# A change to a kernel

A Trainium2 kernel in raw Bass. Each change is traced through the code before it is run; then its result is given, and at the end why.

## The inputs

From the reference program:

~~~python
D_MODEL = 1024
BATCH = 1
SEQ = 1024
DEPTH = 2
ML_HEADS = 4
ML_DK = 64
ML_DV = 128
ML_CHUNK = 64
CONV_K = 4
GLA_HEADS = 4
GLA_DK = 64
GLA_DV = 128
GLA_CHUNK = 64
GLA_LOWRANK = 16
GLA_TAU = 16.0
ML_QK_W = ML_HEADS * ML_DK
ML_V_W = ML_HEADS * ML_DV
GLA_QK_W = GLA_HEADS * GLA_DK
GLA_V_W = GLA_HEADS * GLA_DV
AB_SPLITS = (2 * ML_QK_W, ML_V_W, ML_V_W, ML_HEADS, ML_HEADS, GLA_QK_W, GLA_QK_W, GLA_V_W, GLA_V_W, GLA_LOWRANK)
AB_IN = sum(AB_SPLITS)
AB_OUT = ML_V_W + GLA_V_W
SWA_Q_HEADS = 16
SWA_KV_HEADS = 2
SWA_HEAD_DIM = 64
SWA_GROUP = SWA_Q_HEADS // SWA_KV_HEADS
WINDOW = 128
ROT_DIM = SWA_HEAD_DIM // 4
ROPE_THETA = 500000.0
QKV_W = (SWA_Q_HEADS + 2 * SWA_KV_HEADS) * SWA_HEAD_DIM
N_GROUPS = 4
EXPERTS_PER_GROUP = 8
N_EXPERTS = N_GROUPS * EXPERTS_PER_GROUP
TOP_K = 2
D_FF_EXPERT = 512
MOE_BLOCK = 128
EPS = 1e-6
kernel_name = "hybrid_mlstm_gla_swa_hmoe"
F32 = jnp.float32
~~~

The reference program's inputs, by name, type and shape:

~~~text
x: float32 [1, 1024, 1024]
positions: int32 [1, 1024]
mix_norm: float32 [2, 1024]
ffn_norm: float32 [2, 1024]
final_norm: float32 [1024]
ab_w_in: float32 [1, 1024, 3096]
ab_conv_w: float32 [1, 4, 512]
ab_conv_b: float32 [1, 512]
ml_igate_b: float32 [1, 4]
ml_fgate_b: float32 [1, 4]
ml_head_norm: float32 [1, 512]
gla_w_lr_up: float32 [1, 16, 256]
gla_gate_b: float32 [1, 256]
gla_head_norm: float32 [1, 512]
ab_w_out: float32 [1, 1024, 1024]
swa_w_qkv: float32 [1, 1024, 1280]
swa_b_qkv: float32 [1, 1280]
swa_sinks: float32 [1, 16]
swa_w_o: float32 [1, 1024, 1024]
swa_b_o: float32 [1, 1024]
router_group_w: float32 [2, 1024, 4]
router_group_b: float32 [2, 4]
router_expert_w: float32 [2, 1024, 32]
router_expert_b: float32 [2, 32]
expert_w_gate: float32 [2, 32, 1024, 512]
expert_w_up: float32 [2, 32, 1024, 512]
expert_w_down: float32 [2, 32, 512, 1024]
~~~

## The kernel

This version passes the check below. Parts that the changes do not touch are left out, as marked.

~~~python
from contextlib import ExitStack
import concourse.bass as bass
from concourse import mybir
F32 = mybir.dt.float32
F32R = mybir.dt.float32r
I32 = mybir.dt.int32
U32 = mybir.dt.uint32
ALU = mybir.AluOpType
ACT = mybir.ActivationFunctionType
AX = mybir.AxisListType
ds = bass.ds
P = 128
BANK = 512
EPS = 1e-6
NEG = -1e30
ML_HEADS, GLA_HEADS, DK, DV = 4, 4, 64, 128
CONV_K = 4
LOWRANK = 16
GLA_CHUNK = 64
GLA_TAU = 16.0
Q_HEADS, KV_HEADS, HEAD_DIM, WINDOW = 16, 2, 64, 128
# ... lines 22 to 24 left out
N_EXPERTS = N_GROUPS * PER_GROUP
def bc(ap, axis, n):
    a = ap.unsqueeze(axis)
    shape = list(a.shape)
    shape[axis] = n
# ... lines 30 to 53 left out
TABLE = LEVELS * N_EXPERTS
UNUSED = 4096
FAR = 99.0
class Routing:
    def __init__(self, mem):
        self.hot, self.top = mem.sb("hot", [P, 2, 2, N_EXPERTS]), mem.sb("top", [P, 2, 8])
        self.rows_u, self.rows_y = mem.sb("rows_u", [P, TABLE], I32), mem.sb("rows_y", [P, TABLE], I32)
# ... lines 61 to 123 left out
def enter_tokens(mm, R, entered):
    for k in range(2):
        last = mm(entered, R.slot_hot[:, k], R.block_hot[:, k].rearrange("p l n -> p (l n)"), start=(k == 0), stop=(k == 1))
    return last
def take_entries(v, R, t, entered):
    if t == 0:
        return v.tensor_copy(R.made, entered)
    return v.tensor_tensor(R.made, R.made, entered, ALU.add)
def take_levels(v, dve, c, R, counted):
    full = R.flags[:, 0:LEVELS]
    v.tensor_reduce(R.g_top, counted, AX.X, ALU.max)
# ... lines 135 to 140 left out
def make_tables(v, dve, R):
    v.tensor_scalar(R.none, R.made, 0.0, float(UNUSED + 1), ALU.is_equal, ALU.mult)
    dve.drain()
    v.scalar_tensor_tensor(R.table, R.made, -1.0, R.none, ALU.add, ALU.add)
    dve.drain()
    v.tensor_copy(R.rows_y[:], R.table)
    dve.drain()
    return v.tensor_scalar(R.rows_u[:], R.rows_y[:], 1, None, ALU.logical_shift_right)
def split_tensor(mem, name, shape):
    return mem.sb(f"{name}_hi", shape, F32R), mem.sb(f"{name}_lo", shape, F32R)
class FirstExpert:
    def __init__(self, mem, layer):
        self.hi_ready = mem.sem(f"first{layer}_hi_ready")
        self.gathered = [mem.sem(f"first{layer}_gathered{j}") for j in range(2)]
    def place(self, nc, layer, keeper):
        with ExitStack() as under:
# ... lines 157 to 164 left out
            self.x_rows = [mem.sb(f"x_rows{j}", [P, 1024]) for j in range(2)]
def experts(nc, keeper, c, A, layer, R, logits, weight, u_rows, y_rows, raw, raw_ready, over, after, ahead):
    E, UNITS, RAW, SPLIT = N_EXPERTS, 12, len(raw), 4
# ... lines 168 to 171 left out
    with ExitStack() as ctx:
# ... lines 173 to 175 left out
        x_rows = two("x_rows", [P, 1024])
        x_hi, x_lo = split_tensor(mem, "x", [P, 8, P])
        split = [(ahead.w_hi[u] if u < 2 else hi, lo) for u, (hi, lo) in enumerate(split)]
        x_rows = ahead.x_rows
# ... lines 180 to 186 left out
        rows_u, rows_y = R.rows_u, R.rows_y
# ... lines 188 to 195 left out
        gathered, scattered = ahead.gathered, [mem.sem(f"scattered{j}") for j in range(2)]
# ... lines 197 to 200 left out
        hi_ready = ahead.hi_ready
# ... lines 202 to 231 left out
        def gpsimd(pool):
            pool.sem_inc(y_free, 1)
            def scatter(e):
                pool.wait_ge(y_copied, e + 2)
                pool.indirect_dma_start(y_rows, bass.IndirectOffsetOnAxis(ap=rows_y[:, e:e + 1], axis=0), y[e % 2][:], None,
                                        bounds_check=2047, oob_is_err=False).then_inc(scattered[e % 2], 16)
            def finish(e):
                pool.wait_ge(scattered[e % 2], 16 * (e // 2) + 16 + 16 * (e % 2))
                pool.sem_inc(y_free, 1)
            def gather(e):
                if e >= 2:
# ... lines 243 to 248 stand in the diff
            pool.indirect_dma_start(y_rows, bass.IndirectOffsetOnAxis(ap=rows_y[:, E - 1:E], axis=0), y[1][:], None,
                                    bounds_check=2047, oob_is_err=False).then_inc(scattered[1], 16)
            gather(2)
            gather(3)
            for e in range(E - 1):
                scatter(e)
                if e == 0:
                    pool.wait_ge(scattered[1], 16)
                    pool.sem_inc(y_free, 1)
                if e + 4 < E:
                    gather(e + 4)
# ... lines 260 to 264 left out
        def tensor(pe):
            pe.sem_inc(unit_done, SPLIT)
            pe.sem_inc(hid_turned_s, 1)
            def turn_x(e, j, pair):
                pe.wait_ge(gathered[j], 16 * pair + 16)
                for k in range(8):
                    last = nc.tensor.transpose(x_turned[:, k], x_rows[j][:, k * P:(k + 1) * P], c["ident"][:])
# ... lines 272 to 310 left out
            pe.wait_ge(gathered[0], 16)
            for half in range(2):
                for k in range(4 * half, 4 * half + 4):
                    last = nc.tensor.transpose(x_turned[:, k], x_rows[0][:, k * P:(k + 1) * P], c["ident"][:])
# ... lines 315 to 337 left out
        def scalar(act):
            def make_hi(unit):
                act.wait_ge(raw_ready[raw_slot(unit)], loaded_count(unit))
                act.wait_ge(unit_done, number(unit) + 1)
                nc.scalar.activation(split[split_slot(unit)][0][:], raw[raw_slot(unit)][:], ACT.Copy).then_inc(hi_ready, 1)
            def x_high(e):
                act.wait_ge(x_turned_s, e + 1)
                nc.scalar.activation(x_hi[:], x_turned[:], ACT.Copy).then_inc(x_hi_s, 1)
# ... lines 346 to 349 left out
            def hid_high(e):
                act.wait_ge(hid_turned_s, e + 2)
                nc.scalar.activation(hid_hi[:], hid_turned[:], ACT.Copy).then_inc(hid_hi_s, 1)
            def copy_y(e, j, down_unit):
                act.wait_ge(unit_done, done_count(down_unit))
                act.wait_ge(y_free, e + 1)
                nc.scalar.activation(y[j][:], y_out[:], ACT.Copy).then_inc(y_copied, 1)
# ... lines 357 to 360 left out
            for half, (turned, done) in enumerate(((first_turned, first_hi), (x_turned_s, x_hi_s))):
                act.wait_ge(turned, 1)
                nc.scalar.activation(x_hi[:, 4 * half:4 * half + 4], x_turned[:, 4 * half:4 * half + 4], ACT.Copy).then_inc(done, 1)
# ... lines 364 to 393 left out
            nc.scalar.activation(last_hi[:], y_out[:], ACT.Copy, scale=w_slot[:] if weighted else 1.0).then_inc(last_hi_made, 1)
# ... lines 395 to 397 left out
        def vector(dve):
# ... lines 399 to 438 left out
            v.tensor_copy(token[:], rows_u[:, E - 1:E])
# ... lines 440 to 467 left out
            with dve.Fori(0, last_pair) as pair:
                for q in range(2):
                    e, u = 2 * pair + 1 + q, 6 * q
                    for ahead in range(4, 7):
                        make_lo((pair, u + ahead))
# ... lines 473 to 512 left out
def experts_over(nc, keeper, c, A, layer, R, u_rows, y_rows):
# ... lines 514 to 517 left out
    with ExitStack() as ctx:
        mem = Memory(nc, ctx, f"over{layer}", keeper)
        mem.sb("first", [P, 3 * 2048])
        x_rows, x_cols = mem.sb("x_rows", [P, 1024]), mem.sb("x_cols", [P, 8, P])
# ... lines 522 to 528 left out
        names = ("weights", "gathered", "x_turned_", "x_cols_", "multiplied", "silued", "hid_", "hid_turned_", "hid_cols_", "y_made", "y_copied", "scattered", "stored", "ended")
# ... lines 530 to 548 left out
        def gpsimd(pool):
            def clear():
                nc.gpsimd.memset(x_rows[:], 0.0)
                pool.sem_inc(s["stored"], 1)
# ... lines 553 to 555 left out
            def body(b, e):
                nc.gpsimd.tensor_copy(idx_u[:], R.rows_u[:, ds(b + E, 1)])
                pool.drain()
                pool.indirect_dma_start(x_rows[:], None, u_rows, bass.IndirectOffsetOnAxis(ap=idx_u[:], axis=0),
                                        bounds_check=1023, oob_is_err=False).then_inc(s["gathered"], 16)
# ... lines 561 to 563 left out
                pool.indirect_dma_start(y_rows, bass.IndirectOffsetOnAxis(ap=idx_y[:], axis=0), y[:], None,
                                        bounds_check=2047, oob_is_err=False).then_inc(s["scattered"], 16)
                pool.wait_ge(s["scattered"], 16 * b + 16)
                pool.sem_inc(s["stored"], 1)
            each_block(pool, body, clear, end)
        def tensor(pe):
            pe.sem_inc(s["y_made"], 1)
            def body(b, e):
                pe.wait_ge(s["gathered"], 16 * b + 16)
                for k in range(8):
                    last = nc.tensor.transpose(x_turned[:, k], x_rows[:, k * P:(k + 1) * P], c["ident"][:])
# ... lines 575 to 592 left out
        def scalar(act):
            def body(b, e):
# ... lines 595 to 597 left out
                act.wait_ge(s["stored"], b + 1)
                nc.scalar.activation(y[:], y_out[:], ACT.Copy).then_inc(s["y_copied"], 1)
# ... lines 600 to 614 left out
def load_first_units(sp, A, layer, raw, raw_ready, slots=range(6)):
    for m, (name, e) in enumerate((("expert_w_gate", 0), ("expert_w_up", 0), ("expert_w_gate", 1))):
        src = A[name][layer, e].rearrange("(p a k) n -> a p k n", p=P, a=2)
        for half in range(2):
            s = 2 * m + half
            if s not in slots:
                continue
            sp.dma_start(raw[s][:].rearrange("p (k n) -> p k n", k=4), src[half]).then_inc(raw_ready[s], 16)
def moe(nc, keeper, c, A, layer, R, logits, weight, u_rows, y_rows, raw, raw_ready, after, ahead):
    with ExitStack() as ctx:
        Memory(nc, ctx, f"ring{layer}").sb("raw", [P, len(raw), 2048])
        over = experts_over(nc, keeper, c, A, layer, R, u_rows, y_rows)
        return experts(nc, keeper, c, A, layer, R, logits, weight, u_rows, y_rows, raw, raw_ready, over, after, ahead)
# ... lines 628 to 712 left out
def layer0(nc, c, A, h, row_loads, const_loads, logits, router, gate_rows, u_rows, R, raw_ring, ring_ready, ahead):
    T, SLOTS, RAW, UNITS = 8, 3, 3, 9
    with ExitStack() as ctx:
        ahead.place(nc, 0, None)
# ... lines 717 to 737 left out
        slots = mem.sb("slots", [P, SLOTS, 1024])
# ... lines 739 to 741 left out
        gain_row, r_cols = mem.sb("gain_row", [P, 1024]), mem.sb("r_cols", [P, 8, P])
# ... lines 743 to 754 left out
        chunks = lambda x: x.rearrange("p (k n) -> p k n", n=P)
# ... lines 756 to 767 left out
        root, scale, square = mem.sb("root", [P, T]), mem.sb("scale", [P, T]), mem.sb("square", [P, DV])
        pairs = [mem.ps(f"pair{j}", [P, 1024]) for j in range(4)]
        bank = lambda n: pairs[n // 2][:, (n % 2) * BANK:(n % 2 + 1) * BANK]
        x_turned = [chunks(pairs[2 + j][:]) for j in range(2)]
        AB, C_, G24, G13 = (bank(n) for n in (4, 5, 6, 7))
        P_, Q_ = bank(2), bank(3)
# ... lines 774 to 776 left out
        counted = bank(1)[:, 0:N_EXPERTS]
        MIXED = T - 2
        out_bank = lambda u, half: Q_ if u < MIXED else (AB, C_)[half]
        sum_bank = lambda u, b: P_ if u < MIXED or (u, b) == (MIXED, 1) else G13 if (u, b) == (T - 1, 0) else G24
        row_bank = lambda u, half: Q_ if (u, half) < (MIXED - 1, 1) else bank(1 - half)
        inter_of = lambda t: pairs[1 if t == 0 else 0][:, 0:720].rearrange("p (h n) -> p h n", h=4)
        U_of = lambda t: pairs[1 if t == 0 else 0][:, 700:700 + 2 * (DV + 1)].rearrange("p (a n) -> p a n", a=2)
        names = ("rows_ready", "consts_ready", "filled", "by_channel_turned", "by_channel_made", "small_ready", "small_split", "rooted", "rows_made", "turned_u",
                 "u_hi_made", "u_lo_made", "small_made", "small_copied", "unit_hi_made", "unit_lo_made", "unit_done", "made", "taken", "gated",
                 "cleared", "if_turned", "if_made", "gates_log", "logf_made", "cum_made", "r_made", "diag_made", "z_made", "z_abs", "z_min", "z_logged",
                 "la_made", "spread_made", "spread_taken", "sums_made", "sums_taken", "m_made", "m_carried", "big_m_made", "last_made", "neg_made", "exp_made",
                 "shift_made", "summed", "activated", "decayed", "states_clear",
                 "scores_even", "scored", "prob_made", "prob_turned", "prob_copied", "att_masked", "k_end_made", "k_turned", "k_rows_made", "k_end_copied",
# ... lines 790 to 796 stand in the diff
        w_in = A["ab_w_in"][0].rearrange("(k p) n -> k p n", p=P)
        w_in_small = A["ab_w_in"][0].rearrange("(k p) n -> p k n", p=P)
        w_out = A["ab_w_out"][0].rearrange("(k p) n -> k p n", p=P)
        x_tiles = A["x"][0].rearrange("(t p) d -> t p d", p=P)
        SLABS, IF0, LR0 = (0, 1544, 1024, 2568, 512, 2056), 1536, 3080
        GATES, VALUES, N, GROUPS = 16, 32, 48, 24
        value = lambda t, mixer, a, b: h[:, t, mixer * BANK + a:mixer * BANK + b]
        span = lambda t: slice(P * t, P * (t + 1))
        place = lambda i: (i + 5) % UNITS
        taken_after = lambda n: n if n <= GATES else n - (VALUES - GATES)
        with nc.Block() as block:
            @block.sync
            def _(sp):
# ... lines 810 to 839 left out
                def load_gates(t):
                    sp.dma_start(slots[:, t % SLOTS], gate_rows[t * P:(t + 1) * P, :]).then_inc(gates_ready[t % SLOTS], 16)
                def load_x_again(t):
                    sp.wait_ge(s["rows_gated"], t + 1)
                    sp.dma_start(slots[:, t % SLOTS], x_tiles[t]).then_inc(x_back[t % SLOTS], 16)
                for k in range(6):
                    load_w(k)
                sp.wait_ge(s["made"], N)
                for j in range(2):
                    sp.wait_ge(gates_kept[j], 16 * 8)
                load_gates(0)
                load_w(6)
                load_w(7)
                load_gates(1)
                sp.dma_start(gain_row[:], broadcast_row(A["ffn_norm"][0], P)).then_inc(s["gain_ready"], 16)
                load_gates(2)
                load_x_again(0)
# ... lines 857 to 862 stand in the diff
                    if t + SLOTS < T:
                        sp.wait_ge(stored[t % SLOTS], 16 * (t // SLOTS + 1))
                        load_gates(t + SLOTS)
                    if t + 3 == T:
                        sp.wait_ge(s["gla_made"], T)
                        sp.wait_ge(s["prob_made"], T)
                        load_first_units(sp, A, 0, raw_ring, ring_ready)
                for j, n in enumerate((3, 3, 2)):
                    sp.wait_ge(stored[j], 16 * n)
                sp.wait_ge(s["consts_ready"], 16 * len(const_loads))
            @block.gpsimd
            def _(pool):
# ... lines 875 to 889 left out
                pool.wait_ge(s["r_made"], 1)
# ... lines 891 to 899 left out
                def end_keys(t):
                    by_chunk = lambda x: x.rearrange("p a (c t) -> p a c t", t=GLA_CHUNK)
# ... lines 902 to 909 left out
                    for a in range(2):
                        last = g.tensor_tensor(by_chunk(k_end[t % 2][:])[:, a], by_chunk(gqk[:, 2:4, span(t)])[:, a], bc(g_exp[:, a, 2 * t:2 * t + 2], 2, GLA_CHUNK), ALU.mult)
                    last.then_inc(s["k_end_made"], 1)
                end_keys(0)
                end_keys(1)
                end_keys(2)
                pool.wait_ge(s["router_ready"], 32)
                g.tensor_tensor(router[:], router[:], bc(c["ffn_gain0"], 2, 36), ALU.mult).then_inc(s["router_scaled"], 1)
                for t in range(3, T):
                    end_keys(t)
                pool.wait_ge(s["o_made"], 2 * T)
# ... lines 921 to 935 stand in the diff
                pe.wait_ge(s["filled"], 1)
                def turn_x(t):
                    pe.wait_ge(s["rows_made"], t + 1)
                    if t >= 2:
                        pe.wait_ge(s["u_lo_made"], t - 1)
                    for k in range(8):
                        last = nc.tensor.transpose(x_turned[t % 2][:, k], rows[t % 2][:, k * P:(k + 1) * P], c["ident"][:])
                    last.then_inc(s["turned_u"], 1)
                def small_product(half):
                    out = bank((2, 4)[half])[0:40]
# ... lines 946 to 1004 left out
                def sum_alpha(i):
                    pair, half = i // 2, i % 2
                    pe.wait_ge(s["la_made"], 1)
                    pe.wait_ge(s["r_made"], 1)
# ... lines 1009 to 1137 left out
                def turn_rows(u, half):
# ... lines 1139 to 1143 left out
                    elif half == 0:
                        if u >= 1:
                            pe.wait_ge(s["logits_made"], u)
# ... lines 1147 to 1151 left out
                def route_product(u, part=range(8)):
                    if u == 0:
                        pe.wait_ge(s["router_scaled"], 1)
                    for k in part:
# ... lines 1156 to 1159 left out
                        elif k == 0 and u > MIXED:
                            pe.wait_ge(s["logits_made"], u)
# ... lines 1162 to 1164 left out
                def rank(t):
                    pe.wait_ge(s["chosen"], t + 1)
                    rank_tokens(mm, c, R, logits, t, ranks_at(t)).then_inc(s["ranked"], 1)
                def enter(t):
                    pe.wait_ge(s["marked"], t + 1)
                    enter_tokens(mm, R, entered_at(t)).then_inc(s["entered"], 1)
                def count():
                    mm(counted, c["ones"][:], R.both[:, T - 1], start=True, stop=False)
                    mm(counted, c["ones"][:], logits[:, T - 1, 4:36], start=False, stop=True).then_inc(s["counted"], 1)
# ... lines 1174 to 1306 left out
            def _(act):
# ... lines 1308 to 1311 left out
                def x_root(t):
# ... lines 1313 to 1315 left out
                    a.activation(root[:, t:t + 1], c["sums"][:, t:t + 1], ACT.Sqrt, bias=c["eps"][:], scale=1.0 / 1024).then_inc(s["rooted"], 1)
                def u_high(t):
                    act.wait_ge(s["turned_u"], t + 1)
                    a.activation(u_hi[:, t], x_turned[t % 2], ACT.Copy).then_inc(s["u_hi_made"], 1)
                def unit_high(i):
# ... lines 1321 to 1328 left out
                    a.activation(unit_hi[:, place(i)], raw[i % RAW][:], ACT.Copy, scale=c["mix_gain0"][:, i % 8:i % 8 + 1]).then_inc(s["unit_hi_made"], 1)
                def copy_small(half):
# ... lines 1331 to 1334 left out
                    a.activation(lowrank[0:LOWRANK, half * BANK:(half + 1) * BANK], x[0:LOWRANK], ACT.Copy).then_inc(s["small_copied"], 1)
                    a.activation(if_cols[:, half * BANK:(half + 1) * BANK], x[32:40], ACT.Copy).then_inc(s["small_copied"], 1)
# ... lines 1337 to 1342 left out
                def decays(i):
# ... lines 1344 to 1347 left out
                    a.activation(shrink[:, pair, cols_i], bank(4 + i % 2), ACT.Exp, scale=-1.0)
# ... lines 1349 to 1384 left out
                a.activation(lexp[:], fabs[:], ACT.Exp, scale=-1.0)
                a.activation(z_log, z_log, ACT.Exp, scale=-1.0)
# ... lines 1387 to 1424 left out
                def copy_k_end(t):
# ... lines 1426 to 1428 left out
                    a.activation(k_end_rows[:], C_[:, 256:512], ACT.Copy).then_inc(s["k_end_copied"], 1)
                def copy_prob(t):
# ... lines 1431 to 1433 left out
                    a.activation(prob_t[:], AB, ACT.Copy).then_inc(s["prob_copied"], 1)
                def w_high(k):
                    act.wait_ge(w_ready[k], 16)
                    a.activation(w_hi[:, k], w_raw[:, k], ACT.Copy, scale=c["y_gain"][:, k:k + 1]).then_inc(s["w_hi_made"], 1)
                def scale_ml(t):
                    act.wait_ge(s["comb_made"], t + 1)
                    for head in range(4):
                        x = value(t, 0, head * DV, (head + 1) * DV)
                        last = a.activation(x, x, ACT.Copy, scale=inv[:, t, head:head + 1], accum_out=mean[:, t, head:head + 1])
                    last.then_inc(s["ml_scaled"], 1)
                    act.drain()
                def copy_gla(t):
                    act.wait_ge(s["gla_made"], t + 1)
                    a.activation(value(t, 1, 0, BANK), G24, ACT.Copy).then_inc(s["gla_copied"], 1)
                    act.drain()
                def squares(t):
# ... lines 1450 to 1457 left out
                    a.activation(rstd[:, t], spread[:, t], ACT.Sqrt, bias=c["eps"][:], scale=1.0 / DV).then_inc(s["spread_done"], 1)
                def scale_outputs(t):
                    act.wait_ge(s["rstd_made"], t + 1)
                    for mixer in range(2):
                        for head in range(4):
                            x, factor = value(t, mixer, head * DV, (head + 1) * DV), rstd[:, t, 4 * mixer + head:4 * mixer + head + 1]
                            if mixer == 0:
                                last = a.activation(x, x, ACT.Identity, scale=factor, bias=shift[:, t, head:head + 1])
                            else:
                                last = a.activation(x, x, ACT.Copy, scale=factor)
                    last.then_inc(s["rows_scaled"], 1)
                def out_high(u, half):
                    act.wait_ge(s["o_turned"], 2 * u + half + 1)
                    if half == (u >= MIXED) and u >= 1:
                        act.wait_ge(s["o_made"], 2 * u)
                    a.activation(o_hi[:, 4 * half:4 * half + 4], chunks(out_bank(u, half)), ACT.Copy).then_inc(s["o_hi_made"], 1)
                def h_root(u):
                    act.wait_ge(s["h_made"], 2 * u + 2)
                    a.activation(slots[:, u % SLOTS], h[:, u], ACT.Square, accum_out=c["sums"][:, u:u + 1])
                    act.drain()
                    a.activation(root[:, u:u + 1], c["sums"][:, u:u + 1], ACT.Sqrt, bias=c["eps"][:], scale=1.0 / 1024).then_inc(s["h_rooted"], 1)
                def router_cols(u, half):
                    act.wait_ge(s["r_turned"], 2 * u + half + 1)
                    if half == 0 and u >= 1:
# ... lines 1482 to 1491 stand in the diff
                    copy_prob(t)
                    if u >= 0:
                        out_high(u, 0)
                        out_high(u, 1)
                    if w >= 0:
                        h_root(w)
                        router_cols(w, 1)
                    if t < 2:
                        w_high(2 * t)
                        w_high(2 * t + 1)
# ... lines 1502 to 1528 left out
                for u in range(2):
                    act.wait_ge(ring_ready[u], 16)
                    a.activation(ahead.w_hi[u][:], raw_ring[u][:], ACT.Copy).then_inc(ahead.hi_ready, 1)
            @block.vector
            def _(dve):
                v = nc.vector
                flat = lambda x: x[:].rearrange("p t h -> p (t h)")
                def rows_of(t):
                    dve.wait_ge(s["rooted"], t + 1)
                    v.reciprocal(scale[:, t:t + 1], root[:, t:t + 1])
# ... lines 1539 to 1541 left out
                    v.tensor_scalar(rows[t % 2], h[:, t], scale[:, t:t + 1], None, ALU.mult).then_inc(s["rows_made"], 1)
# ... lines 1543 to 1640 left out
                v.tensor_tensor(r[:], if_rows[:, :, 0:4], bcum[:], ALU.subtract).then_inc(s["r_made"], 1)
# ... lines 1642 to 1757 left out
                def out_low(u, half):
                    part = slice(4 * half, 4 * half + 4)
                    dve.wait_ge(s["o_hi_made"], 2 * u + half + 1)
                    v.tensor_tensor(o_lo[:, part], chunks(out_bank(u, half)), o_hi[:, part].bitcast(F32), ALU.subtract).then_inc(s["o_lo_made"], 1)
                def residual(u, b):
                    dve.wait_ge(s["o_made"], 2 * u + b + 1)
                    dve.wait_ge(x_back[u % SLOTS], 16 * (u // SLOTS + 1))
                    part = slice(b * BANK, (b + 1) * BANK)
                    v.tensor_tensor(h[:, u, part], sum_bank(u, b), slots[:, u % SLOTS, part], ALU.add).then_inc(s["h_made"], 1)
                def gate_rows_of(t):
                    dve.wait_ge(s["rows_scaled"], t + 1)
                    dve.wait_ge(gates_ready[t % SLOTS], 16 * (t // SLOTS + 1))
                    v.tensor_tensor(h[:, t], h[:, t], slots[:, t % SLOTS], ALU.mult).then_inc(s["rows_gated"], 1)
                def scale_of(u):
                    dve.wait_ge(s["h_rooted"], u + 1)
                    last = v.reciprocal(scale[:, u:u + 1], root[:, u:u + 1])
                    if u == T - 1:
                        last.then_inc(s["last_scaled"], 1)
                    dve.drain()
                def normed_rows(u):
                    if u == 0:
                        dve.wait_ge(s["gain_ready"], 16)
# ... lines 1780 to 1785 stand in the diff
                        dve.wait_ge(s["ranked"], t_ranked + 1)
                    if t_entered >= 0:
                        dve.wait_ge(s["entered"], t_entered + 1)
                    last = v.scalar_tensor_tensor(logits[:, u], logits_at(u), scale[:, u:u + 1], c["router_b"][:, 0], ALU.mult, ALU.add)
                    if t_ranked >= 0:
                        last = take_ranks(v, R, t_ranked, ranks_at(t_ranked))
                    if t_entered >= 0:
                        last = take_entries(v, R, t_entered, entered_at(t_entered))
                    last.then_inc(s["logits_made"], 1)
                    dve.drain()
                    choose_experts(v, dve, c, R, logits, u).then_inc(s["chosen"], 1)
                def mark(t):
                    mark_places(v, dve, c, R, t).then_inc(s["marked"], 1)
                def entries_of(t):
                    dve.wait_ge(s["entered"], t + 1)
                    take_entries(v, R, t, entered_at(t))
                def ranks_of(t):
                    dve.wait_ge(s["ranked"], t + 1)
# ... lines 1804 to 1855 left out
                gate_rows_of(b)
                take_logits(a - 1, a - 2, a - 3)
                out_low(b, 0)
                mark(a - 2)
                residual(a, 1)
                out_low(b, 1)
                scale_of(a)
                normed_rows(a)
                dve.wait_ge(s["ranked"], a)
                entries_of(a - 2)
                ranks_of(a - 1)
# ... lines 1867 to 1872 stand in the diff
                ranks_of(a)
# ... lines 1874 to 1887 stand in the diff
    GROUPS, PER, T = 4, 4, 8
    LAST = GROUPS * T
    OUT = PER * HEAD_DIM
    W_O_AT = range(3, 11)
    with ExitStack() as ctx:
        ahead.place(nc, 1, keeper)
        with ExitStack() as under:
            first = Memory(nc, under, "l1o", keeper)
            first.sb("before", [P, 5 * 2048])
            o_hi, o_lo = split_tensor(first, "o", [P, 8, P])
        mem = Memory(nc, ctx, "l1", keeper)
# ... lines 1899 to 1924 left out
        root, scale, neg_sinks = mem.sb("root", [P, T]), mem.sb("scale", [P, T]), mem.sb("neg_sinks", [P, Q_HEADS])
# ... lines 1926 to 1928 left out
        chunks = lambda x: x.rearrange("p (k n) -> p k n", k=8)
        heads4 = lambda x: x.rearrange("p (h b n) -> p h b n", h=PER, b=2)
        u_cols = chunks(work[1][:])
        u_hi, u_lo = ([chunks(split_work[first + 2 * j][:]) for j in range(2)] for first in (3, 4))
        q_cols, prob_t = [chunks(work[j][:]) for j in range(2)], work[2][:]
        masked = [work[n][:] for n in (3, 4, 5)]
        r_rows = [q[:, t, 0:1024] if t < 5 else late[:, t - 5] for t in range(T)]
        r_cols = chunks(bias_o)
        turned = mem.ps("turned", [P, 8, P])
        wide = [mem.ps(f"wide{j}", [P, 3 * BANK]) for j in range(2)]
        proj = [w[:, 0:2 * BANK] for w in wide]
        k_turn = [w[:, n_qk + n_kv:n_qk + n_kv + P] for w in wide]
        scores, out, product, Q_ = wide[0][:, 0:2 * BANK], wide[0][:, 2 * BANK:], wide[1][:, 0:2 * BANK], wide[1][:, 2 * BANK:]
        four = lambda x: x.rearrange("p (k n) -> p k n", k=4)
        logit_out, ranks, entered = Q_[:, 0:36], Q_[:, 64:64 + N_EXPERTS], Q_[:, 128:128 + TABLE]
        last_logits = turned[:, 0, 0:36]
        last_ranks, before_last, last_entered, counted = scores[:, 0:N_EXPERTS], scores[:, 64:64 + TABLE], scores[:, BANK:BANK + TABLE], out[:, 0:N_EXPERTS]
        names = ("pos_ready", "bias_ready", "bias_o_ready", "kv_ready", "router_ready", "gain_ready", "reduced", "sines", "tables",
                 "rows_in", "last_in", "combined", "rooted", "u_turned", "hi_made", "f_made", "lo_made", "kv_scaled", "w_hi_made", "w_split",
# ... lines 1948 to 1954 stand in the diff
        import math
        import numpy as np
        part1 = 6.28125
        part2 = float(np.float32(math.floor((2 * math.pi - part1) * 2 ** 21) / 2 ** 21))
        part3 = 2 * math.pi - part1 - part2
        to_whole = 1.5 * 2.0 ** 23
        y_slot = lambda t: 0 if t == 0 else 1 + (t - 1) % 2
        def w_high(act, u):
            act.wait_ge(w_ready[u], 16)
            before.until_last_unit(act, 4 + u // 2)
            for k in (2 * u, 2 * u + 1):
                last = nc.scalar.activation(w_hi[:, k], w_in_raw[u][:, k % 2], ACT.Copy, scale=c["mix_gain1"][:, k:k + 1])
# ... lines 1967 to 1977 left out
        def scalar_early(act):
# ... lines 1979 to 1983 left out
            a.activation(half_sin[:], ang[:], ACT.Sin, scale=0.5)
# ... lines 1985 to 2007 left out
        def sync(sp):
# ... lines 2009 to 2037 left out
            for t in range(T):
                sp.wait_ge(s["r_rows_made"], t + 1)
                sp.dma_start(u_rows[t * P:(t + 1) * P, :], r_rows[t]).then_inc(stored[t % 3], 16)
                if t == 4:
                    sp.wait_ge(s["o_turned"], 12)
                    for j, n in enumerate((2, 2, 1)):
                        sp.wait_ge(stored[j], 16 * n)
# ... lines 2045 to 2049 left out
            sp.wait_ge(s["r_made"], T)
            load_first_units(sp, A, 1, raw_ring, ring_ready, range(4, 6))
            for j, n in enumerate((3, 3, 2)):
                sp.wait_ge(stored[j], 16 * n)
        def gpsimd(pool):
# ... lines 2055 to 2077 left out
                rotate(t)
                if t == 0:
                    pool.wait_ge(s["bias_o_ready"], 16)
                pool.wait_ge(s["u_turned"], t + 1)
                pool.wait_ge(s["rooted"], t + 1)
                g.tensor_tensor(h[:, t], h[:, t], bias_o, ALU.add).then_inc(s["h_biased"], 1)
            pool.wait_ge(s["router_ready"], 32)
            g.tensor_tensor(router[:], router[:], bc(c["ffn_gain1"], 2, 36), ALU.mult).then_inc(s["router_scaled"], 1)
            pool.wait_ge(s["o_made"], 2 * T)
            pool.wait_ge(stored[2], 32)
            g.memset(ahead.x_rows[0][:], 0.0)
# ... lines 2089 to 2098 stand in the diff
                if t >= 1:
                    pe.wait_ge(s["f_made"], t)
                for k in range(8):
                    last = nc.tensor.transpose(turned[:, k], h[:, t, k * P:(k + 1) * P], c["ident"][:])
                last.then_inc(s["u_turned"], 1)
            def split_product(out_cols, hi, lo, w_done, part=range(8)):
                for k in part:
                    if w_done is not None:
                        pe.wait_ge(s["w_split"], w_done + k // 2)
                    for b in range(2):
                        cols = slice(b * BANK, (b + 1) * BANK)
# ... lines 2110 to 2112 left out
            def last_rows(t):
# ... lines 2114 to 2229 left out
            def turn_rows(u, half):
                pe.wait_ge(s["h_made"], 2 * u + half + 1)
                if half == 0:
                    if u >= 1:
                        pe.wait_ge(s["logits_made"], u)
# ... lines 2235 to 2241 left out
            def route_product(u, part=range(8)):
                if u == 0:
                    pe.wait_ge(s["router_scaled"], 1)
# ... lines 2245 to 2248 left out
                if k == 7:
                    last.then_inc(s["r_made"], 1)
            def rank(t, dst):
                pe.wait_ge(s["chosen"], t + 1)
                rank_tokens(nc.tensor.matmul, c, R, logits, t, dst).then_inc(s["ranked"], 1)
            def enter(t, dst):
                pe.wait_ge(s["marked"], t + 1)
                enter_tokens(nc.tensor.matmul, R, dst).then_inc(s["entered"], 1)
            def count():
                nc.tensor.matmul(counted, c["ones"][:], R.both[:, T - 1], start=True, stop=False)
                nc.tensor.matmul(counted, c["ones"][:], logits[:, T - 1, 4:36], start=False, stop=True).then_inc(s["counted"], 1)
            def between(n, g, late):
# ... lines 2261 to 2289 left out
                elif (g, late) == (2, 1):
# ... lines 2291 to 2296 left out
                    if 2 <= u - 1 < T - 1:
                        enter(u - 3, entered)
# ... lines 2299 to 2308 left out
            last_rows(0)
# ... lines 2310 to 2339 left out
        def scalar(act):
            a = nc.scalar
            def root_of(t):
# ... lines 2343 to 2345 left out
                a.activation(root[:, t:t + 1], c["sums"][:, t:t + 1], ACT.Sqrt, bias=c["eps"][:], scale=1.0 / 1024).then_inc(s["rooted"], 1)
            def u_high(t):
# ... lines 2348 to 2350 left out
                a.activation(u_hi[t % 2], turned[:], ACT.Copy).then_inc(s["hi_made"], 1)
            def u_copy(t):
# ... lines 2353 to 2355 left out
                a.activation(u_cols, turned[:], ACT.Copy).then_inc(s["f_made"], 1)
            def w_o_high(k):
                act.wait_ge(w_ready[k // 2], 32)
                a.activation(w_hi[:, k], w_raw[:, k], ACT.Copy).then_inc(s["w_hi_made"], 1)
# ... lines 2360 to 2366 left out
            def copy_turned(G):
# ... lines 2368 to 2371 left out
                a.activation(prob_t[:, 0:n * P].rearrange("p (k q) -> p k q", k=n), turned[:, 0:n], ACT.Copy).then_inc(s["prob_copied"], 1)
            def out_high(u, half):
# ... lines 2374 to 2376 left out
                a.activation(o_hi[:, 4 * half:4 * half + 4], four(Q_), ACT.Copy).then_inc(s["o_hi_made"], 1)
            def h_root(u):
# ... lines 2379 to 2381 left out
                a.activation(root[:, u:u + 1], c["sums"][:, u:u + 1], ACT.Sqrt, bias=c["eps"][:], scale=1.0 / 1024).then_inc(s["h_rooted"], 1)
            def router_cols(u, half):
# ... lines 2384 to 2386 left out
                elif half == 0:
                    act.wait_ge(s["r_made"], u)
                a.activation(r_cols[:, 4 * half:4 * half + 4], four(Q_), ACT.Copy).then_inc(s["r_cols_made"], 1)
# ... lines 2390 to 2392 left out
            for k in range(8):
                last = a.activation(w_kv[:, k], w_kv[:, k], ACT.Copy, scale=c["mix_gain1"][:, k:k + 1])
# ... lines 2395 to 2403 left out
            a.activation(q_cols[0], turned[:], ACT.Copy).then_inc(s["q_copied"], 1)
# ... lines 2405 to 2430 left out
            for u in range(2):
                act.wait_ge(ring_ready[u], 16)
                a.activation(ahead.w_hi[u][:], raw_ring[u][:], ACT.Copy).then_inc(ahead.hi_ready, 1)
        def vector(dve):
# ... lines 2435 to 2452 left out
            def scale_of(t):
                dve.wait_ge(s["rooted"], t + 1)
                v.reciprocal(scale[:, t:t + 1], root[:, t:t + 1])
# ... lines 2456 to 2462 left out
            def take_qkv(t):
# ... lines 2464 to 2466 left out
                v.scalar_tensor_tensor(q[:, t], wide[t % 2][:, 0:n_qk], scale[:, t:t + 1], row_a[:, 0:n_qk], ALU.mult, ALU.add).then_inc(s["taken"], 1)
                v.scalar_tensor_tensor(vals[:, t], wide[t % 2][:, n_qk:n_qk + n_kv], scale[:, t:t + 1], row_a[:, n_qk:], ALU.mult, ALU.add)\
# ... lines 2469 to 2519 left out
            def h_scale(u):
                dve.wait_ge(s["h_rooted"], u + 1)
                v.reciprocal(scale[:, u:u + 1], root[:, u:u + 1])
                dve.drain()
            def normed_rows(u):
                if u == 0:
                    dve.wait_ge(s["gain_ready"], 16)
                by_chunk = lambda x: x.rearrange("p (q k) -> p k q", k=8)
                v.scalar_tensor_tensor(chunks(r_rows[u]), by_chunk(h[:, u]), scale[:, u:u + 1], by_chunk(row_a[:, 0:1024]), ALU.mult, ALU.mult)\
                    .then_inc(s["r_rows_made"], 1)
            def take_logits(u):
                dve.wait_ge(s["r_made"], u + 1)
                if 1 <= u < T - 1:
                    dve.wait_ge(s["ranked"], u)
                if 2 <= u < T - 1:
                    dve.wait_ge(s["entered"], u - 1)
                last = v.scalar_tensor_tensor(logits[:, u], logit_out if u + 1 < T else last_logits, scale[:, u:u + 1], c["router_b"][:, 1], ALU.mult, ALU.add)
                if 1 <= u < T - 1:
                    last = take_ranks(v, R, u - 1, ranks)
                if 2 <= u < T - 1:
                    last = take_entries(v, R, u - 2, entered)
                last.then_inc(s["logits_made"], 1)
                dve.drain()
                choose_experts(v, dve, c, R, logits, u).then_inc(s["chosen"], 1)
            def place_late(t):
                dve.wait_ge(s["ranked"], t + 1)
                if t < T - 1:
                    dve.wait_ge(s["entered"], t)
# ... lines 2548 to 2551 left out
                mark_places(v, dve, c, R, t).then_inc(s["marked"], 1)
            def take_late_entries(t):
                dve.wait_ge(s["entered"], t + 1)
# ... lines 2555 to 2579 left out
            for n in range(T + 3):
                u, w = n - 2, n - 3
                for g in range(GROUPS):
# ... lines 2583 to 2601 left out
                        mask(2)
                    if G == 3:
                        store_keys(T - 1, k_turn[1])
                    if g == 2 and 0 <= w < T:
                        take_logits(w)
                    if g == 3 and 1 <= w < T - 1:
                        mark_places(v, dve, c, R, w - 1).then_inc(s["marked"], 1)
                    if G in W_O_AT:
                        w_o_low(W_O_AT.index(G))
            take_late_entries(T - 2)
            place_late(T - 1)
# ... lines 2613 to 2619 stand in the diff
    T, ACC, both = 8, 4, (2, 4, 6)
    with ExitStack() as ctx:
        mem = Memory(nc, ctx, "finish", keeper)
        y = [mem.sb(f"y{j}", [P, 2, 1024]) for j in range(6)]
        diag, gain, junk = mem.sb("diag", [P, T, 2, P]), mem.sb("gain", [P, 1024]), mem.sb("junk", [P, 1024])
        scale, root = mem.sb("scale", [P, T]), mem.sb("root", [P, T])
        mem.sb("pad", [P, 3 * 4096 - 2 * T])
        y += [mem.sb(f"y{j}", [P, 2, 1024]) for j in range(6, T)]
        acc = [mem.ps(f"acc{j}", [P, 1024]) for j in range(ACC)]
        y_ready = [mem.sem(f"y_ready{j}") for j in range(T)]
        diag_made, summed, combined, rooted, gain_ready, made, stored = (
            mem.sem(x) for x in ("diag_made", "summed", "combined", "rooted", "gain_ready", "made", "stored"))
        def sync_early(sp):
            pass
        def sync(sp):
# ... lines 2635 to 2641 left out
            for t in range(T):
                sp.wait_ge(made, t + 1)
                sp.dma_start(out[0, t * P:(t + 1) * P, :], h[:, t]).then_inc(stored, 16)
            sp.wait_ge(stored, 16 * T)
        def gpsimd(pool):
            before.until_last_rows(pool)
        def tensor(pe):
# ... lines 2649 to 2659 left out
            def last_rows(t):
# ... lines 2661 to 2663 left out
            for t in range(T):
                rows(t)
                last_rows(t)
        def scalar_early(act):
            before.until_last_unit(act, 5)
            for t in range(T):
                for k in (0, 1) if t in both else (1,):
                    last = nc.scalar.activation(diag[:, t, k], c["ident"][:], ACT.Copy, scale=weight[:, k, t:t + 1])
# ... lines 2672 to 2676 left out
        def scalar(act):
            for t in range(T):
# ... lines 2679 to 2681 left out
                nc.scalar.activation(root[:, t:t + 1], c["sums"][:, t:t + 1], ACT.Sqrt, bias=c["eps"][:], scale=1.0 / 1024).then_inc(rooted, 1)
        def vector(dve):
# ... lines 2684 to 2691 left out
            def normed(t):
# ... lines 2693 to 2695 left out
                nc.vector.reciprocal(scale[:, t:t + 1], root[:, t:t + 1])
                dve.drain()
                nc.vector.scalar_tensor_tensor(h[:, t], h[:, t], scale[:, t:t + 1], gain[:], ALU.mult, ALU.mult).then_inc(made, 1)
# ... lines 2699 to 2707 left out
    S.sync, S.gpsimd, S.tensor, S.scalar, S.vector, S.sync_early, S.scalar_early, S.vector_early = sync, gpsimd, tensor, scalar, vector, sync_early, scalar_early, vector_early
def program(nc, A, out):
    u_rows = nc.dram_tensor("u_rows", (1024, 1024), F32, kind="Internal").ap()
    gate_rows = nc.dram_tensor("gate_rows", (1024, 1024), F32, kind="Internal").ap()
    y_rows = nc.dram_tensor("y_rows", (2048, 1024), F32, kind="Internal").ap()
    with ExitStack() as ctx:
# ... lines 2714 to 2716 left out
        R = Routing(mem)
        c, row_loads, const_loads = make_constants(nc, mem, A)
        ahead = [FirstExpert(mem, layer) for layer in range(2)]
# ... lines 2720 to 2723 left out
        layer0(nc, c, A, h, row_loads, const_loads, logits, router, gate_rows, u_rows, R, raw, ring_ready[0], ahead[0])
        with ExitStack() as life:
            keeper, second = Memory(nc, life, "mid"), Stage()
            first = moe(nc, keeper, c, A, 0, R, logits, weight, u_rows, y_rows, raw, ring_ready[0], second, ahead[0])
            layer1(nc, keeper, first, c, A, h, weight, y_rows, logits, router, u_rows, R, raw, ring_ready[1], second, ahead[1])
            run_both(nc, first, second)
        with ExitStack() as life:
            keeper, second = Memory(nc, life, "end"), Stage()
            first = moe(nc, keeper, c, A, 1, R, logits, weight, u_rows, y_rows, raw, ring_ready[1], second, ahead[1])
# ... lines 2733 to 2752 left out
~~~

## The check

Each version is built for the chip and then run in the instruction-level simulator with its race detector on. The run must end, and the outputs must be finite and agree with the reference within bounds. A version can fail by a data race, a semaphore race, a deadlock, NaN or inf, wrong values, a read of memory that it has not written, or a refusal by the build. The simulator fills memory that was never written with NaN and refuses most reads of bytes that still belong to an earlier tile.

## Change 1, to the kernel above

~~~diff
--- before.py
+++ after.py
@@ -243,6 +243,7 @@
                     pool.wait_ge(x_turned_s, e - 1)
                 pool.indirect_dma_start(x_rows[e % 2][:], None, u_rows, bass.IndirectOffsetOnAxis(ap=rows_u[:, e:e + 1], axis=0),
                                         bounds_check=1023, oob_is_err=False).then_inc(gathered[e % 2], 16)
+            gather(0)
             gather(1)
             over.gpsimd(pool)
             pool.wait_ge(zeroed, 1)
@@ -790,7 +791,7 @@
                  "states_even", "states_made", "s_odd_made", "s_even_made", "ml_made", "comb_made", "state_made", "gla_even", "gla_made", "gla_copied",
                  "ml_scaled", "shifts_made", "spread_done", "rstd_made", "rows_scaled", "rows_gated", "w_hi_made", "w_lo_made", "gain_ready", "router_ready",
                  "o_turned", "o_hi_made", "o_lo_made", "o_made", "h_made", "h_rooted", "r_rows_made", "r_turned", "r_cols_made", "r_done",
-                 "router_scaled", "last_scaled", "last_unit_rows", "logits_made", "chosen", "ranked", "marked", "entered", "counted", "tabled")
+                 "router_scaled", "last_scaled", "last_gained", "last_rows_scaled", "logits_made", "chosen", "ranked", "marked", "entered", "counted")
         s = {n: mem.sem(n) for n in names}
         x_ready, raw_ready, w_ready, gates_ready, x_back, stored, gates_kept = ([mem.sem(f"{n}{j}") for j in range(k)] for n, k in (
             ("x_ready", T), ("raw_ready", RAW), ("w_ready", T), ("gates_ready", SLOTS), ("x_back", SLOTS), ("stored", SLOTS), ("gates_kept", 2)))
@@ -857,6 +858,8 @@
                 load_x_again(1)
                 for t in range(T):
                     sp.wait_ge(s["r_rows_made"], t + 1)
+                    if t + 1 == T:
+                        sp.wait_ge(s["last_rows_scaled"], 1)
                     sp.dma_start(u_rows[t * P:(t + 1) * P, :], slots[:, t % SLOTS]).then_inc(stored[t % SLOTS], 16)
                     if t + 2 < T:
                         load_x_again(t + 2)
@@ -921,15 +924,7 @@
                 g.memset(ahead.x_rows[0][:], 0.0)
                 pool.wait_ge(stored[0], 48)
                 g.memset(ahead.x_rows[1][:], 0.0)
-                pool.wait_ge(s["last_unit_rows"], 1)
-                rows_b = chunks(slots[:, (T - 1) % SLOTS])
-                g.tensor_tensor(rows_b, rows_b, gain_row[:].rearrange("p (q k) -> p k q", k=8), ALU.mult).then_inc(s["r_rows_made"], 1)
                 pool.drain()
-                pool.wait_ge(s["tabled"], 1)
-                pool.wait_ge(stored[1], 48)
-                pool.wait_ge(stored[2], 32)
-                pool.indirect_dma_start(ahead.x_rows[0][:], None, u_rows, bass.IndirectOffsetOnAxis(ap=R.rows_u[:, 0:1], axis=0),
-                                        bounds_check=1023, oob_is_err=False).then_inc(ahead.gathered[0], 16)
             @block.tensor
             def _(pe):
                 mm = nc.tensor.matmul
@@ -1482,10 +1477,10 @@
                         act.wait_ge(s["r_done"], u)
                     a.activation(r_cols[:, 4 * half:4 * half + 4], chunks(row_bank(u, half)), ACT.Copy).then_inc(s["r_cols_made"], 1)
                 def scale_last_rows():
-                    u = T - 1
+                    rows_b = chunks(slots[:, (T - 1) % SLOTS])[:, :, 0:64]
+                    act.wait_ge(s["last_gained"], 1)
                     act.wait_ge(s["last_scaled"], 1)
-                    a.activation(chunks(slots[:, u % SLOTS]), h[:, u].rearrange("p (q k) -> p k q", k=8), ACT.Copy, scale=scale[:, u:u + 1])\
-                        .then_inc(s["last_unit_rows"], 1)
+                    a.activation(rows_b, rows_b, ACT.Copy, scale=scale[:, T - 1:T]).then_inc(s["last_rows_scaled"], 1)
                 copy_k_end(0)
                 for t in range(T):
                     u, w = t - 2, t - 3
@@ -1780,6 +1775,14 @@
                     by_chunk = lambda x: x.rearrange("p (q k) -> p k q", k=8)
                     v.scalar_tensor_tensor(chunks(slots[:, u % SLOTS]), by_chunk(h[:, u]), scale[:, u:u + 1], by_chunk(gain_row[:]), ALU.mult, ALU.mult)\
                         .then_inc(s["r_rows_made"], 1)
+                by_chunk = lambda x: x.rearrange("p (q k) -> p k q", k=8)
+                last_rows = chunks(slots[:, (T - 1) % SLOTS])
+                def gain_last_rows():
+                    v.tensor_tensor(last_rows[:, :, 0:64], by_chunk(h[:, T - 1])[:, :, 0:64], by_chunk(gain_row[:])[:, :, 0:64], ALU.mult)\
+                        .then_inc(s["last_gained"], 1)
+                def norm_last_rows():
+                    v.scalar_tensor_tensor(last_rows[:, :, 64:P], by_chunk(h[:, T - 1])[:, :, 64:P], scale[:, T - 1:T], by_chunk(gain_row[:])[:, :, 64:P],
+                                           ALU.mult, ALU.mult).then_inc(s["r_rows_made"], 1)
                 def take_logits(u, t_ranked, t_entered):
                     dve.wait_ge(s["r_done"], u + 1)
                     if t_ranked >= 0:
@@ -1867,6 +1870,7 @@
                 mark(a - 1)
                 residual(b, 0)
                 take_logits(a, -1, -1)
+                gain_last_rows()
                 residual(b, 1)
                 dve.wait_ge(s["ranked"], a + 1)
                 entries_of(a - 1)
@@ -1874,14 +1878,15 @@
                 mark(a)
                 scale_of(b)
                 take_logits(b, -1, -1)
-                entries_of(a)
+                norm_last_rows()
                 ranks_of(b)
                 mark(b)
+                entries_of(a)
                 dve.wait_ge(s["counted"], 1)
                 take_levels(v, dve, c, R, counted)
                 entries_of(b)
                 dve.drain()
-                make_tables(v, dve, R).then_inc(s["tabled"], 1)
+                make_tables(v, dve, R)
 def layer1(nc, keeper, before, c, A, h, weight, y_rows, logits, router, u_rows, R, raw_ring, ring_ready, S, ahead):
     n_q, n_kv, half = Q_HEADS * HEAD_DIM, KV_HEADS * HEAD_DIM, ROT // 2
     n_qk, n_heads = n_q + n_kv, Q_HEADS + KV_HEADS
@@ -1948,7 +1953,7 @@
                  "qkv_made", "taken", "cleared", "rotated", "h_biased", "k_turned", "keys_made", "q_turned", "q_copied",
                  "scored", "masked_made", "tops_made", "prob_made", "prob_turned", "prob_copied", "out_ready", "out_taken", "q_next",
                  "o_turned", "o_hi_made", "o_lo_made", "o_made", "h_made", "h_rooted", "r_rows_made", "r_turned", "r_cols_made",
-                 "r_made", "router_scaled", "logits_made", "chosen", "ranked", "marked", "entered", "counted", "tabled")
+                 "r_made", "router_scaled", "logits_made", "chosen", "ranked", "marked", "entered", "counted")
         s = {n: mem.sem(n) for n in names}
         w_ready, y_ready, stored = ([mem.sem(f"{n}{j}") for j in range(k)] for n, k in (("w_ready", 4), ("y_ready", 3), ("stored", 3)))
         w_in, w_o = A["swa_w_qkv"][0].rearrange("(k p) n -> p k n", p=P), A["swa_w_o"][0].rearrange("(k p) n -> p k n", p=P)
@@ -2089,10 +2094,6 @@
             pool.wait_ge(stored[0], 48)
             g.memset(ahead.x_rows[1][:], 0.0)
             pool.drain()
-            pool.wait_ge(s["tabled"], 1)
-            pool.wait_ge(stored[1], 48)
-            pool.indirect_dma_start(ahead.x_rows[0][:], None, u_rows, bass.IndirectOffsetOnAxis(ap=R.rows_u[:, 0:1], axis=0),
-                                    bounds_check=1023, oob_is_err=False).then_inc(ahead.gathered[0], 16)
         def tensor(pe):
             def turn_u(t):
                 pe.wait_ge(s["combined"], t + 1)
@@ -2613,7 +2614,7 @@
             dve.wait_ge(s["counted"], 1)
             take_levels(v, dve, c, R, counted)
             take_late_entries(T - 1)
-            make_tables(v, dve, R).then_inc(s["tabled"], 1)
+            make_tables(v, dve, R)
     S.sync, S.gpsimd, S.tensor, S.scalar, S.vector, S.sync_early, S.scalar_early, S.vector_early = sync, gpsimd, tensor, scalar, vector, sync_early, scalar_early, vector_early
     S.until_first_tile = until_first_tile
 def finish(nc, keeper, before, c, A, h, weight, y_rows, out, S):
~~~

### Trace

**1. The hunks in order.**
- experts `gpsimd`: `gather(0)` added, touching `x_rows[0]`, `rows_u[:, 0:1]` and `gathered[0]`.
- layer0 names: `last_unit_rows` and `tabled` go; `last_gained` and `last_rows_scaled` come.
- layer0 sync: the store of tile 7 also waits for `last_rows_scaled`.
- layer0 `gpsimd`: the gain multiply of the last rows and the early gather go, with the waits on `last_unit_rows`, `tabled`, `stored[1]` and `stored[2]`.
- `scale_last_rows`: ScalarE now scales part of slot 1 in place.
- vector: `gain_last_rows` and `norm_last_rows` are defined over slot 1, `h[:, 7]` and `gain_row`.
- vector schedule: `gain_last_rows()` stands between `residual(b, 0)` and `residual(b, 1)`; `norm_last_rows()` follows `take_logits(b, ...)`; `entries_of(a)` moves behind `mark(b)`.
- layer1: `tabled` and the early gather go.

**2. The moved gather.** Is the count on `gathered[0]` still right? The removed instruction added 16 to `ahead.gathered[0]`. `gather(0)` adds 16 to the same semaphore through `gathered[e % 2]`, and `if e >= 2:` skips its wait. `pe.wait_ge(gathered[0], 16)` is still met once, and `gather(2)` still brings 32. The zero fill of `x_rows[0]` precedes it, with `pool.drain()` kept. The table read has the same producer as that of `gather(1)`, which stands on the next line, but the boundary between `make_tables` and the experts' queue is partly left out. `tabled` loses both its increments and its waits, so no wait is orphaned.

**3. Which tiles are a and b.** The tail calls `gate_rows_of(b)`, `normed_rows(a)`, `scale_of(b)`, then `norm_last_rows()` with `scale[:, T - 1:T]`. With T = 8 this makes a = 6 and b = 7. The slot of tile 7 is 7 % 3 = 1. That slot received x through `load_x_again(7)`, issued at t = 5, the third load of slot 1 (tiles 1, 4, 7), so `x_back[1]` reaches 48.

**4. Columns of `gain_last_rows`.** `chunks` views the slot as k = 0..7 by n = 0..127, at column 128k + n. The output `last_rows[:, :, 0:64]` is therefore columns 128k to 128k + 63 for all eight k: 0–63, 128–191, and so on to 896–959. The input `by_chunk(h[:, 7])[:, :, 0:64]` is column 8q + k with q < 64, which is exactly h columns 0–511. Shapes agree at [128, 8, 64], all in SBUF, fp32, legal for `tensor_tensor`. The gain row was awaited by `normed_rows(0)`.

Is h 0–511 complete? `residual(7, 0)` writes it, and `take_logits(6, -1, -1)` lies between with its `dve.drain()`. That read is ordered.

**5. Who still needs slot 1?** `residual(7, 1)` comes next and executes:
`v.tensor_tensor(h[:, u, part], sum_bank(u, b), slots[:, u % SLOTS, part], ALU.add)`
with part = 512:1024 and slot 1. It wants x there. `gain_last_rows` has just written columns 512–575, 640–703, 768–831 and 896–959 of that slot, the k = 4..7 pieces. These 256 columns are both written by the new instruction and read by its immediate successor.

**6. Does anything order that pair?** The waits in between are `dve.wait_ge(s["o_made"], 16)` and `dve.wait_ge(x_back[1], 48)`. The first comes from TensorE, whose last product needs `o_lo_made` from `out_low(b, 1)`, issued earlier than `gain_last_rows`. The second was already met by `residual(7, 0)`. Neither depends on `last_gained`, which only ScalarE awaits. No `dve.drain()` is present. The Trainium skill's VectorE page states that the pipeline flush after each op does not make a same-engine read-after-write safe; a tail just written was read stale without a semaphore or an intervening op. The kernel itself drains between dependent VectorE instructions, as in `make_tables` and `scale_of`. This is an unordered write and read of SBUF on every schedule.

**7. What if the order held?** Then `residual(7, 1)` would add gained rows in place of x on those 256 columns, and tile 7 of h would be wrong. Either way the x needed there is lost.

**8. ScalarE on slot 1.** `h_root(u)` waits for `h_made` at 2u + 2 and writes `slots[:, u % SLOTS]` with squares. `scale_of(7)` needs `h_rooted` at 8, so such a call for tile 7 is needed, although its line is left out. With the printed function, it awaits `h_made` at 16, which `residual(7, 1)` raises after `gain_last_rows`, and covers the gained half with squares. `scale_last_rows` waits for `last_scaled`, which follows `h_rooted`, so it would scale squares rather than h times gain. That is a second, finite error in the stored rows.

**9. `norm_last_rows` and the store.** It writes columns n = 64..127 of each chunk after `scale_of(7)`, whose `dve.drain()` covers `scale`. The squares in those columns are overwritten after `h_rooted` was awaited. ScalarE's half is n = 0..63, disjoint. `r_rows_made` reaches 7 from `normed_rows` and 8 here. The store waits for 8 and for `last_rows_scaled` at 1. No cycle appears: ScalarE needs `last_gained` and `last_scaled`, both issued earlier by VectorE without waiting on that scale.

**10. The reordered `entries_of(a)`.** `mark(7)` now runs before the wait for `entered` at 7. `enter_tokens` reads `R.slot_hot` and `R.block_hot`, with no tile index, and `mark_places` presumably rewrites them. `ranks_of(7)` waits for `ranked` at 8; if TensorE issues `enter(6)` before `rank(7)`, its in-order matmuls close the question. That order, and the banks of `entered_at(6)` and `entered_at(7)`, are in left-out lines. This remains only a possible fault.

**11. Weighing.** The certain fault is the VectorE write of slot 1 by `gain_last_rows`, followed without drain or wait by the read in `residual(7, 1)`. A race detector should meet it during the run, before outputs are compared. Wrong values in h and `u_rows` for tile 7 lie behind it if the detector treats the engine's queue as ordered. The forecast is a data race, with wrong values as second choice.

Verdict before the run: it fails with a data race (chance of passing: 3 in 100).

### Result

The version failed with a data race.

~~~text
RaceCondition: Single-core race (core 0)
READ(l0_slots) without proper synchronization with prior op WRITE(l0_slots) which is DVE instruction #599, but this READ is only synchronized with DVE instructions through #596.
Prior Instruction I-5059 : DVE TensorTensor out=[dt.float32@l0_slots_set+1024:[[3072, 128], [128, 8], [1, 64]]] in=[dt.float32@base_h_set+7168:[[8192, 128], [1, 8], [8, 64]], dt.float32@l0_gain_row_set:[[1024, 128], [1, 8], [8, 64]]] op=AluOpType.mult  update:S[l0_last_gained]++1
Current Instruction I-5062 : DVE TensorTensor wait:S[l0_x_back1]>=48 out=[dt.float32@base_h_set+7680:[[8192, 128], [1, 512]]] in=[dt.float32@l0_pair3_set:[[1024, 128], [1, 512]], dt.float32@l0_slots_set+1536:[[3072, 128], [1, 512]]] op=AluOpType.add  update:S[l0_h_made]++1
~~~

## Trying a fix

Steps 5, 6 and 8: I-5059, #599, is `gain_last_rows` writing slot 1 (`l0_slots`+1024); I-5062 is `residual(7, 1)` reading +1536, ordered only through #596. The gain must follow that read and tile 7's squares. After `scale_of(b)`, `h_rooted` at 8 covers both.

~~~diff
--- before.py
+++ after.py
@@ -1871,5 +1871,4 @@
                 residual(b, 0)
                 take_logits(a, -1, -1)
-                gain_last_rows()
                 residual(b, 1)
                 dve.wait_ge(s["ranked"], a + 1)
@@ -1878,4 +1877,5 @@
                 mark(a)
                 scale_of(b)
+                gain_last_rows()
                 take_logits(b, -1, -1)
                 norm_last_rows()
~~~

`h_root(7)` waits for both halves of h, so `h_rooted` at 8 places the gain behind the residual's read of x and the squares in slot 1. ScalarE still awaits `last_gained`. Counts are unchanged. The remaining risk is `entries_of(a)` behind `mark(b)`, which rests on left-out TensorE order and banks; it could surface as a second race. Chance of passing: 77 in 100.

The patched version passed the check.

The run confirms that the new order is accepted and the values agree; the patched version was not run on a chip. Running the gain behind both the residual and the squares cures the fault, but gives up starting it before `scale` is known. Sending tile 7's squares elsewhere could allow it after `residual(b, 1)` (not run). The tail's `h_root` call rests on left-out lines.

## Why change 1 failed

The rule comes from the message: a VectorE read must be synchronized with an earlier VectorE write of the same bytes. Order alone would not do, since the slot still holds x.

In the earlier kernel, ScalarE filled the slot from `h` only after `last_scaled`, thus after both residuals.

The results on a chip would be wrong too (not run): in program order `residual(b, 1)` takes gained rows for x. If the left-out tail calls the printed `h_root(7)`, scaled squares are then stored in ScalarE's half of the rows.

The trace in hindsight. The trace's forecast was right, and steps 5 and 6 decided it. The message's offsets into `base_h`, 7168 as an input and 7680 as an output, also confirm tile 7 of step 3.

The last sentence of step 7 goes too far: a read that still saw the old bytes would find x. The x is lost where the read sees the new bytes.

Step 8 named a second fault, squares in slot 1, partly from a left-out call. The failing run stopped before showing it; in the patched version the gain stands behind `h_rooted`, so the squares no longer cover it.

Step 10 rested on left-out lines and on "presumably"; the patched version keeps that order of `mark(b)` and `entries_of(a)`, so the simulator accepts it. The same holds for the gather of step 2.

To carry over. When a step is moved earlier and writes into a ring slot, list every remaining reader and scratch writer of that slot after the new position, here the second residual and the square pass, and put the write behind each that needs the old bytes or would overwrite the new ones. Between a VectorE write and a later VectorE read of the same bytes, check for a drain or wait as well; that alone does not keep the old bytes.
